# A change to a kernel

A Trainium2 kernel in raw Bass. Each change is traced through the code before it is run; then its result is given, and at the end why.

## The inputs

From the reference program:

~~~python
D_MODEL = 1024
BATCH = 1
SEQ = 256
DEPTH = 4
N_MIXERS = 3
N_A = (DEPTH + 2) // 3
N_B = (DEPTH + 1) // 3
N_C = DEPTH // 3
N_HEADS = 16
HEAD_DIM = D_MODEL // N_HEADS
D_FF = ((8 * D_MODEL // 3 + 127) // 128) * 128
ROPE_THETA = 500000.0
ROT_DIM = HEAD_DIM // 4
Q_BLOCK = 128
EPS = 1e-6
NEG = -1e30
MOBA_BLOCK = 256
MOBA_TOPK = 3
MOBA_Q_CHUNK = 32
MLA_Q_RANK = 384
MLA_KV_RANK = 256
MLA_NOPE = 64
MLA_ROPE = 32
MLA_V = 64
MLA_IN = MLA_Q_RANK + MLA_KV_RANK + MLA_ROPE
DEPTH_2 = 2
H_A = 4
DH_A = 64
W_A = H_A * 2 * DH_A
ROPE_THETA_2 = 10000.0
H_B = 8
N_B_2 = 64
W_B = H_B * N_B_2
R_W = 64
R_A = 64
R_G = 160
RWKV_LN_EPS = 64e-5
H_C = 4
DK_C = 128
DV_C = 128
W_C = H_C * DK_C
HGRN_CHUNK = 32
D_FF_2 = 2816
N_MOD = 9
P_A = 3 * W_A
P_B = 3 * W_B + R_W + R_A + R_G
P_C = 4 * W_C
P_G = 3 * D_MODEL
P_TOTAL = P_A + P_B + P_C + P_G
_drawn_inputs = setup_inputs
def setup_inputs(seed=0):
    out = dict(first_inputs(seed))
    for name, value in second_inputs(seed + 1).items():
        if name != "x":
            out[name + "_2"] = value
    return out
def setup_inputs(seed=0):
    import zlib
    import numpy as np
    out = dict(_drawn_inputs(seed))
    spreads = {}
    factors = {'norm_ffn1': 3.247,
     'norm_ffn2': 3.848,
     'mla_q_norm': 8.0,
     'mla_kv_norm': 8.0,
     'final_norm': 2.759,
     'norm_w_2': 6.021,
     'qk_norm_w_2': 22.105,
     'lambda_qk_2': 5.908,
     'subln_w_2': 200.0,
     'rwkv_w2_2': 4.087,
     'rwkv_a0_2': 8.0,
     'rwkv_k_k_2': 200.0,
     'rwkv_k_a_2': 4.399,
     'rwkv_ln_w_2': 200.0,
     'rwkv_ln_b_2': 200.0,
     'hgrn_lower_bounds_2': 8.0,
     'hgrn_norm_w_2': 37.126}
    for name, (base, spread) in spreads.items():
        noise = np.random.default_rng([zlib.crc32(name.encode()), seed]).standard_normal(out[name].shape)
        drawn = base * np.exp(spread * noise) if base else spread * noise
        out[name] = __import__('jax').numpy.asarray(drawn.astype(out[name].dtype))
    for name, factor in factors.items():
        out[name] = (out[name] * factor).astype(out[name].dtype)
    return out
~~~

## The kernel

This version passes the check below. Parts that the changes do not touch are left out, as marked.

~~~python
import math
from contextlib import ExitStack
import numpy as np
import concourse.bass as bass
from concourse import mybir
F32 = mybir.dt.float32
F32R = mybir.dt.float32r
I32 = mybir.dt.int32
ALU = mybir.AluOpType
ACT = mybir.ActivationFunctionType
AX = mybir.AxisListType
P = 128
D = 1024
KC = D // P
SEQ = 256
NT = SEQ // P
# ... lines 17 to 25 left out
N_PAIRS = N_HEADS // 2
# ... lines 27 to 33 left out
H_A, DH_A = 4, 64
W_A = H_A * 2 * DH_A
H_B, N_B = 8, 64
W_B = H_B * N_B
# ... lines 38 to 44 left out
BC = W_B // P
BLK = 64
LEVELS = [1, 2, 4, 8, 16, 32, 64]
# ... lines 48 to 62 left out
class Step:
    def __init__(self, s, j=None):
        self.s, self.j = s, j
    def n(self, per=1, add=0):
        fixed = per * self.s + add
        return fixed if self.j is None else fixed + self.j * (2 * per)
    def half(self, per, add=0):
        fixed = per * (self.s // 2) + add
        return fixed if self.j is None else fixed + self.j * per
    def plus(self, k):
        return Step(self.s + k, self.j)
    @property
    def odd(self):
        return self.s % 2
class Events:
    def __init__(self, sem, *names):
        self.sem, self.first, self.order = sem, {}, []
        for name, times in names:
            self.first[name] = len(self.order) + 1
            self.order += [name] * times
        self.raised = 0
    def at(self, layer, name, k=0):
        return self.sem, layer * len(self.order) + self.first[name] + k
    def next(self, name):
        assert self.order[self.raised % len(self.order)] == name, (name, self.raised)
        self.raised += 1
        return self.sem, 1
class Counts:
    def __init__(self):
        self.load = 0
        self.ffn = 0
        self.even = 0
        self.odd = 0
# ... lines 96 to 103 left out
        self.sb = 0
        self.lin = 0
# ... lines 106 to 113 left out
        self.first = 0
        self.rows = 0
        self.entries = 0
        self.split = 0
    def dmas(self, w, per):
        first = self.first + (self.first + w.s) % 2
# ... lines 120 to 124 left out
        self.load = self.first = self.first + loads
# ... lines 126 to 134 left out
def program(nc, A, out):
    ctx = ExitStack()
    with ctx:
        def sb(name, shape, dt=F32):
            return ctx.enter_context(nc.sbuf_tensor(name, shape, dt))
        def sem(name):
            return ctx.enter_context(nc.semaphore(name))
        bank = [ctx.enter_context(nc.psum_tensor(f"bank{i}", [P, 512], F32)) for i in range(8)]
        proj_ps = bank[0:2]
        turn_ps = bank[2]
        down_ps = bank[3:7]
        aux_ps = bank[7]
# ... lines 147 to 149 left out
        wproj = [sb_whole(f"wproj{i}", [P, KC * 512]) for i in range(2)]
        wdown = [sb_whole(f"wdown{i}", [P, 2, D]) for i in range(2)]
        xT = sb_whole("xT", [P, KC, SEQ])
# ... lines 153 to 196 left out
        def view(*shape):
            size = int(np.prod(shape))
            at, place[0] = place[0], place[0] + size
            assert place[0] <= ARENA, place[0]
            flat = arena[:, at:at + size]
            names = "abcd"[:len(shape)]
            return flat if len(shape) == 1 else flat.rearrange(
                f"p ({' '.join(names)}) -> p {' '.join(names)}", **dict(zip(names, shape)))
# ... lines 205 to 207 left out
        ident = sb("ident", [P, P])
# ... lines 209 to 266 left out
            return pair_x_hi_parts[c // BC][:, c % BC, :]
        def pair_half(half):
            return slice(half * PAIR_COLS // 2, (half + 1) * PAIR_COLS // 2)
# ... lines 270 to 275 stand in the diff
        mod_acc += [modrow[:].rearrange("p a n -> p (a n)")[:, 2 * D + b * 256:2 * D + (b + 1) * 256]
                    for b in range(MOD_TILES - len(mod_acc))]
# ... lines 278 to 282 left out
        causal_rev = view(NT, SEQ)
        pastneg = view(NT, SEQ)
        grow = view(D)
# ... lines 286 to 291 left out
        rw_r, rw_k, rw_v_, rw_a = (view(BC, SEQ) for _ in range(4))
        rw_kk, rw_p, rw_t0, rw_t1, rw_t2 = (view(BC, SEQ) for _ in range(5))
        rw_xwa, rw_xg1, rw_xg2 = view(SEQ), view(SEQ), view(SEQ)
        kr_all = view(BC, 2, SEQ)
        kh, bh = view(BC, SEQ), view(BC, SEQ)
        k1, b1 = view(BC, SEQ), view(BC, SEQ)
        kr_in = view(BC, 2, P)
        k_end, b_end = view(BC, P), view(BC, P)
        v_tok = view(NT, W_B)
        w_tok, u_neg = view(W_B), view(W_B)
# ... lines 302 to 318 stand in the diff
        h_x = [view(BC, SEQ) for _ in range(2)]
        h_part = [view(8, P), h_t.rearrange("p c s -> p (c s)").rearrange("p (q n) -> p q n", n=P)]
        h_cross = view(4, P)
        h_g = view(NT, W_C)
        h_v = modrow[:, 2, :].rearrange("p (t n) -> p t n", t=NT)
        mla_c = view(NT, MLA_IN)
# ... lines 325 to 330 left out
        proj_done = sem("proj_done")
        d_in = [sem("wdown_in0"), sem("wdown_in1")]
        f_in = [[sem(f"ffn_in{odd}_{half}") for half in range(2)] for odd in range(2)]
        cols_hi, cols_lo = sem("cols_hi"), sem("cols_lo")
        pair_in = [[sem(f"pair_in{odd}_{half}") for half in range(2)] for odd in range(2)]
# ... lines 336 to 355 left out
        ln_ev = sem("ln_ev")
# ... lines 357 to 367 left out
        final_ready = sem("final_ready")
        head_ss, head_rs = sem("head_ss"), sem("head_rs")
# ... lines 370 to 387 stand in the diff
        hg_abs, hg_ln = Events(sem("hgrn_abs"), ("abs", 1)), Events(sem("hgrn_ln"), ("ln", 1))
        hb_abs, hb_ln = Events(sem("hgrn_abs_lb"), ("abs", 1)), Events(sem("hgrn_ln_lb"), ("ln", 1))
        hg_ex = Events(sem("hgrn_exp"), ("ex", n_lv))
        hg_x = Events(sem("hgrn_x"), ("x", n_lv))
        hg_upd = Events(sem("hgrn_upd"), ("upd", n_lv))
        hg_acc = Events(sem("hgrn_acc"), ("acc", n_lv + 1))
        hg_s = Events(sem("hgrn_s"), ("s", n_lv + 1))
        hg_o = Events(sem("hgrn_o"), ("o", n_lv + 1))
        hg_oc = Events(sem("hgrn_oc"), ("oc", 1))
        hg_ss, hg_rs = Events(sem("hgrn_ss"), ("ss", 1)), Events(sem("hgrn_rs"), ("rs", 1))
        hg_out = Events(sem("hgrn_out"), ("out", 1))
        hg_in = Events(sem("hgrn_in"), ("in", 1))
# ... lines 400 to 402 left out
        hy_in = [[sem(f"hybrid_in{which}_{half}") for half in range(2)] for which in range(3)]
        def hybrid_landed(l, b):
            if b in (4, 8, 10):
                return 2, DMA * (3 * l + (4, 8, 10).index(b) + 1)
            if b % 2:
                return 1, DMA * (HYB // 2 * l + b // 2 + 1)
            return 0, DMA * (4 * l + (0, 2, 6, 12).index(b) + 1)
# ... lines 410 to 412 left out
        first_gate = modrow[:, 0, :].rearrange("p (t n) -> p t n", t=NT)
        parts_hi = Events(sem("parts_hi"), ("x", 2), ("o0", 1), ("o1", 1), ("o2", 2), ("y", 4))
# ... lines 415 to 428 left out
        def _(pool):
# ... lines 430 to 432 left out
            nc.gpsimd.affine_select(out=ident[:, :], in_=ident[:, :], compare_op=ALU.not_equal, fill=1.0,
                                    base=0, pattern=[[-1, P]], channel_multiplier=1).then_inc(ident_ready, 1)
# ... lines 435 to 454 left out
            for kb in range(2):
                for kind in range(2):
                    m = prod_mask[:, kb, kind, :]
                    nc.gpsimd.affine_select(out=m, in_=m, compare_op=ALU.is_ge, fill=0.0, base=kind - 1,
                                            pattern=[[1, P]], channel_multiplier=-1)
            for i, m in enumerate(LEVELS):
                nb = P // (2 * m)
                both = lvl[:, i, :].rearrange("p (g h j) -> p g h j", g=nb, h=2)
                nc.gpsimd.memset(both[:, :, 0, :], 0.0)
                half = both[:, :, 1, :]
                nc.gpsimd.affine_select(out=half, in_=half, compare_op=ALU.is_ge, fill=0.0, base=0,
                                        pattern=[[-2 * m, nb], [0, m]], channel_multiplier=1)
# ... lines 467 to 472 stand in the diff
                                    base=P, pattern=[[-P, NT], [-1, SEQ]], channel_multiplier=1)
            nc.gpsimd.affine_select(out=pastneg[:], in_=pastneg[:], compare_op=ALU.is_ge, fill=NEG,
                                    base=P - 1, pattern=[[-P, NT], [-1, SEQ]],
# ... lines 476 to 501 left out
            def mod_part(i):
                first, last = i * MOD_TILES, (i + 1) * MOD_TILES
# ... lines 504 to 545 left out
            for l in range(DEPTH_2):
# ... lines 547 to 554 left out
                    heads_rms(2, 2 * DH_A, EPS)
                for s in range(4 * LV):
                    i, u = divmod(s, 4)
# ... lines 558 to 566 stand in the diff
                pool.wait_ge(*hg_ss.at(l, "ss"))
                power(DK_C, EPS).then_inc(*hg_rs.next("rs"))
                inverse_rms_rows()
        @block.sync
        def _(sp):
            n = Counts()
            def room(st):
                if st.s >= 2:
                    sp.wait_ge(proj_done, st.n(2, -2))
            def ffn(gate, up, down, lead, after=None, small=None, pairs=None):
                def columns(f, w, d, gate=gate, up=up, dst=None, behind_ffn=True):
# ... lines 578 to 584 left out
                    for half in range(2):
                        rows = slice(half * BC, (half + 1) * BC)
# ... lines 587 to 590 left out
                def rows(f, d):
# ... lines 592 to 621 left out
            def heads_in_halves(w_qkv, i, w):
# ... lines 623 to 625 left out
                for half in range(2):
                    chunks = slice(half * BC, (half + 1) * BC)
# ... lines 628 to 657 left out
            def gate_block(l, b, w, lo):
# ... lines 659 to 671 left out
                for half in range(2):
                    chunks = slice(half * kc // 2, (half + 1) * kc // 2)
# ... lines 674 to 680 left out
            def small_loads():
                def row(i, at, vector):
                    rows = vector.shape[0] // P
# ... lines 684 to 739 left out
        def _(pe):
# ... lines 741 to 1266 left out
            def project_half(block, half, banks=proj_ps, free=False):
                w, width = Step(n.load), block[1]
# ... lines 1269 to 1315 left out
            def rwkv(l):
# ... lines 1317 to 1332 left out
                for c in range(BC):
                    dst, cols, g_ps = lora(c)
                    nc.tensor.matmul(g_ps[:, dst], lora_w[:, 1, cols], rw_xg1[:], start=(c % 2 == 0), stop=False,
                                     skip_group_check=True)
# ... lines 1337 to 1340 left out
                last.then_inc(*rw_pe.next("lora"))
# ... lines 1342 to 1347 left out
                def from_state(ps, c, which, start):
                    return nc.tensor.matmul(ps[:, c * P:(c + 1) * P], kr_in[:, c, which, :], state[:, c, :],
                                            start=start and c == 0, stop=not start, skip_group_check=True)
                def of_heads(ps, t, kind, by, start, stop, heads=range(8)):
                    for q in heads:
                        cols = slice(q * N_B, (q + 1) * N_B)
# ... lines 1354 to 1365 stand in the diff
                head_sums((turn_ps, aux_ps)).then_inc(*rw_pe.next("kk_ss"))
                project_f(block_of(3))
                of_v = 2 * n.lin
                pe.wait_ge(ln_ev, of_v - 1)
                token_rows(0, proj_ps[0])
                pe.wait_ge(ln_ev, of_v)
# ... lines 1372 to 1375 left out
                last.then_inc(*rw_pe.next("vtok"))
                token_rows(1, proj_ps[1])
                pe.wait_ge(*rw_v.at(l, "rk"))
                pe.wait_ge(ln_ev, 2 * n.lin)
                head_sums(proj_ps).then_inc(*rw_pe.next("bonus"))
                project_f(HGRN_BLOCKS[1:2], (turn_ps, aux_ps), free=True)
                pe.wait_ge(*rw_act.at(l, "vtok_c"))
                token_rows(0, down_ps[0])
                pe.wait_ge(*rw_v.at(l, "scaled"))
                for c in range(BC):
                    nc.tensor.transpose(down_ps[2][:, c * P:(c + 1) * P], k_end[:, c, :], ident[:, :])
# ... lines 1387 to 1406 stand in the diff
                y_ps = (proj_ps[0], proj_ps[1], turn_ps, aux_ps)
                for u in range(4):
                    pe.wait_ge(*rw_v.at(l, "xt", u))
                    if u == 2:
                        pe.wait_ge(*rw_act.at(l, "wc0"))
# ... lines 1412 to 1467 stand in the diff
                    last = from_state(turn_ps, c, 0, False)
# ... lines 1469 to 1481 stand in the diff
                w_of = {"hi": block_hi(b),
                        "lo": raw_and_lo(b, w.odd)[1][:, 0:kc * 512].rearrange("p (c n) -> p c n", c=kc)}
# ... lines 1484 to 1497 left out
                pe.wait_ge(ln_ev, 2 * n.lin - 1)
                products(0, "hi", "hi", True, False)
                products(0, "lo", "hi", False, False)
                products(0, "hi", "lo", False, True).then_inc(proj_done, 1)
                pe.wait_ge(ln_ev, 2 * n.lin)
# ... lines 1503 to 1506 left out
                products(1, "lo", "hi", False, True).then_inc(proj_done, 1)
                n.loaded(1, 0)
                n.lin += 1
            def hgrn(l):
                def values(i):
                    pe.wait_ge(*hg_acc.at(l, "acc", i))
                    if i == 0:
                        pe.wait_ge(ln_ev, 2 * n.lin)
                    for t in range(NT):
                        for c in range(BC):
                            cols = slice(c * P, (c + 1) * P)
# ... lines 1518 to 1520 left out
                                                        stop=(t == 0 and i == n_lv - 1 and c == BC - 1))
                            elif t == 1:
# ... lines 1523 to 1539 stand in the diff
                turn(BC)
                pe.wait_ge(*hg_in.at(l, "in"))
                pe.wait_ge(*hg_upd.at(l, "upd"))
                for q in range(8):
                    c, toks = q // 2, slice((q % 2) * P, (q % 2 + 1) * P)
                    last = nc.tensor.matmul(down_ps[q // 4][:, (q % 4) * P:(q % 4 + 1) * P], hk[:, c, toks],
                                            hq[:, c, toks], start=True, stop=True)
                last.then_inc(*hg_s.next("s"))
                for i in range(n_lv):
# ... lines 1549 to 1554 stand in the diff
                        for q in range(8):
                            c, toks = q // 2, slice((q % 2) * P, (q % 2 + 1) * P)
                            last = nc.tensor.matmul(banks[q // 4][:, (q % 4) * P:(q % 4 + 1) * P], x[:, c, toks],
# ... lines 1558 to 1565 left out
                pe.wait_ge(*hg_oc.at(l, "oc"))
# ... lines 1567 to 1617 left out
        def _(act):
# ... lines 1619 to 1674 left out
            def ffn(scaled, lead, ffn_next, gain, final=False, besides={}, pairs_next=False):
                def step(k, st, w):
# ... lines 1677 to 1837 left out
            def attend_diff(l):
                pairs, done = H_A, n.diff
                first, loads = n.pair, n.load
# ... lines 1841 to 1939 left out
            def rwkv(l):
# ... lines 1941 to 1945 left out
                def lora_out():
                    act.wait_ge(*rw_pe.at(l, "lora"))
                    w0, a0 = VEC_2["w0"], VEC_2["a0"]
# ... lines 1949 to 1957 left out
                def kk_norm():
# ... lines 1959 to 1962 left out
                    last.then_inc(*rw_act.next("kk_norm"))
# ... lines 1964 to 1972 left out
                act.wait_ge(ln_ev, 2 * n.lin)
                keep(modrow[:, 2, :], proj_ps, range(1))
                act.wait_ge(*rw_pe.at(l, "vtok"))
                for t in range(NT):
                    last = nc.scalar.copy(v_tok[:, t, :], down_ps[t][:, :])
                last.then_inc(*rw_act.next("vtok_c"))
                keep(modrow[:, 2, :], proj_ps, range(1, 2))
                nc.scalar.preload_act_table_set("natural_log_exp_and_others")
                act.wait_ge(*rw_v.at(l, "expo"))
                nc.scalar.activation(kr_all[:, :, 0], kr_all[:, :, 0], ACT.Exp)
                nc.scalar.activation(kr_all[:, :, 1], rw_p, ACT.Exp)
# ... lines 1984 to 1986 left out
                nc.scalar.activation(k_end, k_end, ACT.Exp).then_inc(*rw_act.next("exps"))
                keep(f_raw, (turn_ps, aux_ps), range(2))
                keep(g_raw, (down_ps[0], aux_ps), range(1))
# ... lines 1990 to 2010 stand in the diff
                    act.wait_ge(*rw_pe.at(l, f"o{t}"))
                    nc.scalar.copy(tok[:, t, 0:W_B], proj_ps[t][:, :]).then_inc(*rw_act.next(f"oc{t}"))
            def round_block(l, b, halves=range(2)):
                st = Step(n.load + b)
                kc = BC if b % 2 and b < 12 else KC
                if 2 < b < 12 and b % 2:
                    act.wait_ge(proj_done, 2 * (n.load + b - 2) + 2)
                for half in halves:
                    which, count = hybrid_landed(l, b)
                    act.wait_ge(hy_in[which][half], count)
                    chunks = slice(half * kc // 2, (half + 1) * kc // 2)
                    src = raw_and_lo(b, st.odd)[0][:, 0:kc * 512].rearrange("p (c n) -> p c n", c=kc)
                    nc.scalar.copy(rounded(block_hi(b)[:, chunks, :]), src[:, chunks, :]).then_inc(hy_hi, 1)
            def hgrn(l):
# ... lines 2025 to 2039 left out
                for i, m in enumerate(LEVELS + [P]):
# ... lines 2041 to 2044 left out
                    nc.scalar.activation(e[:, :, 1], f[:, :, 1], ACT.Exp)
                    nc.scalar.activation(e[:, :, 0], g[:, :, 0], ACT.Exp).then_inc(*hg_ex.next("ex"))
                    if i == 0:
# ... lines 2048 to 2054 stand in the diff
                        for half in range(2):
                            chunks = slice(half * BC, (half + 1) * BC)
                            nc.scalar.copy(rounded(xg_hi[:, chunks, :]), xT[:, chunks, :]).then_inc(*parts_hi.next("x"))
                    if i == 2:
                        nc.scalar.copy(rounded(o_hi[0][:]), oT[0][:]).then_inc(*parts_hi.next("o0"))
                    if i == 3:
                        act.wait_ge(*rw_v.at(l, "out"))
                        nc.scalar.copy(rounded(o_hi[1][:]), oT[1][:]).then_inc(*parts_hi.next("o1"))
# ... lines 2063 to 2067 left out
                last.then_inc(*hg_oc.next("oc"))
                nc.scalar.activation(first_gate, first_gate, ACT.Sigmoid).then_inc(first_gate_ready, 1)
            def hybrid(l):
# ... lines 2071 to 2073 left out
                for b in range(0, 12, 2):
                    for t in range(NT if b else 0):
                        if t == 0:
                            act.wait_ge(ln_ev, 2 * (n.lin + b))
                        act.wait_ge(proj_done, 2 * (n.load + b) + 1 + t)
                        nc.scalar.activation(gate[:, t, :], proj_ps[t][:, :], ACT.Sigmoid).then_inc(ln_ev, 1)
# ... lines 2080 to 2092 left out
                for g in range(4):
                    ps, done, seen = ((turn_ps, tr_even, n.even), (aux_ps, tr_odd, n.odd))[g % 2]
# ... lines 2095 to 2104 left out
            def row(i, at, vector):
                rows = vector.shape[0] // P
# ... lines 2107 to 2174 left out
        def _(v):
# ... lines 2176 to 2645 left out
            def rwkv(l):
# ... lines 2647 to 2699 left out
                first = rw_p[:, :, P + BLK - 1:P + BLK].broadcast_to([P, BC, BLK])
# ... lines 2701 to 2703 left out
                V.tensor_tensor(kr_in[:, :, 1, BLK:P], rw_p[:, :, P + BLK:SEQ], first, ALU.add)\
                    .then_inc(*rw_v.next("expo"))
                v.wait_ge(*rw_pe.at(l, "bonus"))
# ... lines 2707 to 2709 left out
                v.wait_ge(*rw_act.at(l, "exps"))
# ... lines 2711 to 2722 left out
                v.sem_inc(*rw_v.next("scaled"))
                q_n = "p q n -> p (q n)"
                for k in range(16):
                    t, q = divmod(k, 8)
                    v.wait_ge(*rw_pe.at(l, "mat", k))
                    V.tensor_tensor(mats(t, q).rearrange(q_n), down_ps[q % 4][:, :],
                                    prod_mask[:].rearrange("p a b n -> p (a b n)"), ALU.mult)\
# ... lines 2730 to 2753 stand in the diff
                v.drain()
                V.tensor_tensor(h_t, h_t, f_in, ALU.max).then_inc(*hg_abs.next("abs"))
                v.wait_ge(*rw_act.at(l, "oc1"))
                o, sq = (tok[:, :, k * W_B:(k + 1) * W_B].rearrange("p t (h d) -> p t h d", d=N_B) for k in range(2))
# ... lines 2758 to 2760 left out
                V.tensor_scalar(ln_ss[:, :], ln_ss[:, :], 1.0 / N_B, None, ALU.mult)
# ... lines 2762 to 2766 left out
                V.tensor_reduce(stats[0], sq, AX.X, ALU.add).then_inc(*rw_v.next("ln_ss"))
                decays(l)
                v.wait_ge(*rw_pool.at(l, "ln_rs"))
                V.tensor_tensor(o, o, stats[1].unsqueeze(3).broadcast_to([P, NT, H_B, N_B]), ALU.mult)\
                    .then_inc(*rw_v.next("ln"))
# ... lines 2772 to 2784 left out
            def rest_of_block(l, b, halves=range(2)):
# ... lines 2786 to 2788 left out
                for half in halves:
                    v.wait_ge(hy_hi, split_count(l, b) + 1 + half)
                    chunks = slice(half * kc // 2, (half + 1) * kc // 2)
                    V.tensor_tensor(rounded(rest[:, chunks, :]), raw[:, chunks, :], block_hi(b)[:, chunks, :],
                                    ALU.subtract).then_inc(hy_lo, 1)
            def hgrn(l):
# ... lines 2795 to 2838 left out
                V.tensor_tensor(rounded(o_lo[0][:]), oT[0][:], o_hi[0][:], ALU.subtract).then_inc(*parts_lo.next("o0"))
# ... lines 2840 to 2846 left out
                for half in range(2):
                    chunks = slice(half * BC, (half + 1) * BC)
# ... lines 2849 to 2854 left out
            def finish_hgrn(l):
                o, _ = hgrn_views()
# ... lines 2857 to 2863 left out
                V.tensor_tensor(rounded(o_lo[1][:]), oT[1][:], o_hi[1][:], ALU.subtract).then_inc(*parts_lo.next("o1"))
# ... lines 2865 to 2876 left out
            def hybrid(l, then):
# ... lines 2878 to 2914 left out
                for g in range(4):
                    if g == 2:
                        rest_of_block(l, 12)
                    ps, copied = ((turn_ps, ev_even), (aux_ps, ev_odd))[g % 2]
# ... lines 2919 to 3040 left out
PAIR_COLS = KC * 384
# ... lines 3042 to 3055 left out
MOD_TILES = DEPTH_2 * N_MOD * D // 256 // MOD_PARTS
# ... lines 3057 to 3063 left out
        part = math.floor(rest * 2.0 ** e) / 2.0 ** e
# ... lines 3065 to 3096 left out
~~~

## The check

Each version is built for the chip and then run in the instruction-level simulator with its race detector on. The run must end, and the outputs must be finite and agree with the reference within bounds. A version can fail by a data race, a semaphore race, a deadlock, NaN or inf, wrong values, a read of memory that it has not written, or a refusal by the build. The simulator fills memory that was never written with NaN and refuses most reads of bytes that still belong to an earlier tile.

## Change 1, to the kernel above

~~~diff
--- before.py
+++ after.py
@@ -270,6 +270,8 @@
         gate = sb("gate", [P, NT, 512])
         lora_w = sb("lora_w", [P, 3, W_B])
         lvl = sb("lvl", [P, len(LEVELS), P])
+        lvl_blocks = sb("lvl_blocks", [P, len(LEVELS) - 1, BLK])
+        ident_blocks = sb("ident_blocks", [P, BLK])
         mod_tile = [mod_zone[:, 0:2 * D].rearrange("p (c n) -> p c n", c=KC),
                     modrow[:].rearrange("p a n -> p (a n)")[:, 0:2 * D].rearrange("p (c n) -> p c n", c=KC)]
         mod_acc = [mod_zone[:, 2 * D + b * 256:2 * D + (b + 1) * 256] for b in range(3 * W_B // 256)]
@@ -302,17 +304,19 @@
         assert place[0] <= ARENA
         place[0] = 0
         mats_first = view(8, 4, P)
-        inv, invT, y_sb, part = ([view(4, P) for _ in range(2)] for _ in range(4))
+        inverses = [view(2, 4, BLK) for _ in range(4)]
+        diag, part = ([view(4, BLK) for _ in range(4)] for _ in range(2))
         kb_tok = view(2, W_B)
         state = view(BC, P)
         place[0] = 9 * BC * SEQ + 3 * SEQ
-        for chains in (inv, invT, y_sb, part):
-            chains += [view(4, P) for _ in range(2)]
+        y_sb = [view(4, BLK) for _ in range(4)]
         late_mats = [x[:].rearrange("p a n -> p (a n)").rearrange("p (q k n) -> p q k n", q=4, k=4) for x in wdown]
         def mats(t, q):
             return mats_first[:, q] if t == 0 else late_mats[q // 4][:, q % 4]
         def chain_mats(u, kind):
             return mats_first[:, 4 * u:4 * u + 4, kind] if u < 2 else late_mats[u - 2][:, :, kind]
+        rows_of = [slice(0, BLK), slice(BLK, P)]
+        solve_ps = (aux_ps, down_ps[1])
         place[0] = 0
         hq, hk, hf, hs = (view(BC, SEQ) for _ in range(4))
         h_t, h_e = view(BC, SEQ), view(BC, SEQ)
@@ -370,18 +374,17 @@
         small_in = sem("small_in")
         shift_part = sem("shift_part")
         tiles = range(NT)
-        LV = len(LEVELS) - 1
+        LV = len(LEVELS) - 2
         rw_v = Events(sem("rwkv_vector"), ("kk_sq", 1), ("rk", 1), ("expo", 1), ("scaled", 1),
-                      ("mats", 16), ("xt", 4), ("x", 4 * LV), ("un0", 1), ("state_c", 1), ("un1", 1),
+                      ("mats", 16), ("xt", 4), ("x", 4 * LV), ("neg0", 2), ("step0", 2), ("un0", 2), ("state_c", 1),
+                      ("neg1", 2), ("step1", 2), ("un1", 2),
                       ("ln_ss", 1), ("ln", 1), ("out", 1))
         rw_pe = Events(sem("rwkv_tensor"), ("lora", 1), ("kk_ss", 1), ("vtok", 1), ("bonus", 1), ("kb_turn", 1),
-                       ("mat", 16), ("w0", 1), ("x0", 4), ("u0", 1), ("state", 1),
-                       ("w1", 1), ("o0", 1), ("u1", 1), ("o1", 1))
+                       ("mat", 16), ("w0", 1), ("x0", 4), ("first0", 2), ("moved0", 2), ("u0", 2), ("state", 1),
+                       ("w1", 1), ("o0", 1), ("first1", 2), ("moved1", 2), ("u1", 2), ("o1", 1))
         rw_y, rw_z = Events(sem("rwkv_y"), ("y", 4 * LV)), Events(sem("rwkv_z"), ("z", 4 * LV))
-        inv_turned = Events(sem("inverse_turned"), ("turn", 4 * (LV - 1)))
-        inv_copied = Events(sem("inverse_copied"), ("copy", 4 * (LV - 1)))
         rw_act = Events(sem("rwkv_scalar"), ("lora_in", 1), ("lora_out", 1), ("kk_norm", 1), ("vtok_c", 1),
-                        ("exps", 1), ("kb_c", 1), ("wc0", 1), ("x0c", 4), ("yc", 4 * LV), ("wc1", 1),
+                        ("exps", 1), ("kb_c", 1), ("diag", 4), ("wc0", 1), ("x0c", 4), ("yc", 4 * LV), ("wc1", 1),
                         ("oc0", 1), ("oc1", 1))
         rw_pool = Events(sem("rwkv_pool"), ("et", 4 * LV), ("ln_rs", 1))
         n_lv = len(LEVELS) + 1
@@ -467,6 +470,12 @@
                 pool.drain()
                 nc.gpsimd.affine_select(out=half, in_=half, compare_op=ALU.is_ge, fill=0.0, base=m - 1,
                                         pattern=[[2 * m, nb], [0, m]], channel_multiplier=-1)
+            pool.drain()
+            for rows in rows_of:
+                nc.gpsimd.tensor_copy(lvl_blocks[rows], lvl[rows, 0:len(LEVELS) - 1, rows])
+                pool.drain()
+                nc.gpsimd.tensor_copy(ident_blocks[rows], ident[rows, rows])
+                pool.drain()
             nc.gpsimd.affine_select(out=causal[:], in_=causal[:], compare_op=ALU.is_ge, fill=NEG,
                                     base=0, pattern=[[P, NT], [-1, SEQ]], channel_multiplier=1)
             nc.gpsimd.affine_select(out=causal_rev[:], in_=causal_rev[:], compare_op=ALU.is_ge, fill=NEG,
@@ -558,9 +567,9 @@
                     if i:
                         pool.wait_ge(*rw_y.at(l, "y", s - 4))
                     else:
-                        pool.wait_ge(*rw_v.at(l, "mats", 8 * (u // 2) + 7))
-                    nc.gpsimd.tensor_tensor(part[u], chain_mats(u, 2),
-                                            lvl[:, i + 1, :].unsqueeze(1).broadcast_to([P, 4, P]),
+                        pool.wait_ge(*rw_act.at(l, "diag", u))
+                    nc.gpsimd.tensor_tensor(part[u], diag[u],
+                                            lvl_blocks[:, i + 1, :].unsqueeze(1).broadcast_to([P, 4, BLK]),
                                             ALU.mult).then_inc(*rw_pool.next("et"))
                 pool.wait_ge(*rw_v.at(l, "ln_ss"))
                 power(N_B, RWKV_LN_EPS).then_inc(*rw_pool.next("ln_rs"))
@@ -1354,12 +1363,32 @@
                         last = nc.tensor.matmul(ps[:, cols], mats(t, q)[:, kind], by[:, cols], start=start and q == 0, stop=stop,
                                                 skip_group_check=True)
                     return last
-                def inverse_times(t):
-                    for q in range(8):
-                        cols = slice(q * N_B, (q + 1) * N_B)
-                        last = nc.tensor.matmul(aux_ps[:, cols], invT[2 * t + q // 4][:, q % 4], w_tok[:, cols],
-                                                start=True, stop=True)
-                    last.then_inc(*rw_pe.next(f"u{t}"))
+                def block_times(t, blk):
+                    name, rows = ("first", "u")[blk], rows_of[blk]
+                    for g in range(2):
+                        if blk:
+                            pe.wait_ge(*rw_v.at(l, f"step{t}", g))
+                        for q in range(4 * g, 4 * g + 4):
+                            cols = slice(q * N_B, (q + 1) * N_B)
+                            at = slice((4 * blk + q % 4) * N_B, (4 * blk + q % 4 + 1) * N_B)
+                            last = nc.tensor.matmul(solve_ps[g][rows, at], inverses[2 * t + g][rows, 0, q % 4, :],
+                                                    w_tok[rows, cols], start=True, stop=True)
+                        last.then_inc(*rw_pe.next(f"{name}{t}"))
+                def first_moved(t):
+                    for g in range(2):
+                        pe.wait_ge(*rw_v.at(l, f"neg{t}", g))
+                        for q in range(4 * g, 4 * g + 4):
+                            cols = slice(q * N_B, (q + 1) * N_B)
+                            at = slice(q % 4 * N_B, (q % 4 + 1) * N_B)
+                            last = nc.tensor.matmul(solve_ps[g][BLK:P, at], mats(t, q)[0:BLK, 2, BLK:P], u_neg[0:BLK, cols],
+                                                    start=True, stop=True)
+                        last.then_inc(*rw_pe.next(f"moved{t}"))
+                def state_part(which, by):
+                    for c in range(BC):
+                        cols = slice(c * P, (c + 1) * P)
+                        last = nc.tensor.matmul(down_ps[0][:, cols], kb_tok[:, which, cols], by[:, cols],
+                                                start=which == 0 and c == 0, stop=which == 1, skip_group_check=True)
+                    return last
                 project_f(block_of(2))
                 pe.wait_ge(*rw_v.at(l, "kk_sq"))
                 pe.wait_ge(*rw_act.at(l, "lora_out"))
@@ -1387,20 +1416,21 @@
                     last = nc.tensor.transpose(down_ps[3][:, c * P:(c + 1) * P], b_end[:, c, :], ident[:, :])
                 last.then_inc(*rw_pe.next("kb_turn"))
                 pe.wait_ge(*rw_act.at(l, "kb_c"))
-                for k in range(16):
+                for k in range(0, 16, 2):
                     t, q = divmod(k, 8)
                     if k >= 4:
-                        pe.wait_ge(*rw_v.at(l, "mats", k - 4))
-                    c, base = q // 2, 64 * (q % 2)
-                    ps = down_ps[q % 4][:, :].rearrange("p (a b n) -> p a b n", a=2, b=2)
-                    rows = slice(base, base + 64)
+                        pe.wait_ge(*rw_v.at(l, "mats", k - 3))
+                    c = q // 2
                     for a, sources in enumerate(((kh, k1), (bh, b1))):
                         for blk, src in enumerate(sources):
                             lo = t * P + blk * BLK
-                            last = nc.tensor.matmul(ps[:, a, :, blk * BLK:(blk + 1) * BLK],
-                                                    src[rows, c, t * P:(t + 1) * P],
-                                                    kr_all[rows, c, :, lo:lo + BLK], start=True, stop=True)
-                    last.then_inc(*rw_pe.next("mat"))
+                            for odd, rows in enumerate(rows_of):
+                                ps = down_ps[(q + odd) % 4][:, :].rearrange("p (a b n) -> p a b n", a=2, b=2)
+                                last = nc.tensor.matmul(ps[:, a, :, blk * BLK:(blk + 1) * BLK],
+                                                        src[rows, c, t * P:(t + 1) * P],
+                                                        kr_all[rows, c, :, lo:lo + BLK], start=True, stop=True)
+                                if (a, blk) == (1, 1):
+                                    last.then_inc(*rw_pe.next("mat"))
                 pe.wait_ge(*rw_v.at(l, "mats", 7))
                 of_heads(turn_ps, 0, 0, v_tok[:, 0], True, True).then_inc(*rw_pe.next("w0"))
                 token_rows(1, aux_ps)
@@ -1412,56 +1442,52 @@
                     if u == 3:
                         pe.wait_ge(ln_ev, 2 * n.lin)
                     for q in range(4):
-                        last = nc.tensor.transpose(y_ps[u][:, q * P:(q + 1) * P], invT[u][:, q, :], ident[:, :])
+                        for rows in rows_of:
+                            last = nc.tensor.matmul(y_ps[u][rows, q * BLK:(q + 1) * BLK], inverses[u][rows, 0, q, :],
+                                                    ident_blocks[rows, :], start=True, stop=True)
                     last.then_inc(*rw_pe.next("x0"))
                 def product_with_inverse(s):
                     i, u = divmod(s, 4)
                     if i:
-                        pe.wait_ge(*inv_copied.at(l, "copy", s - 4))
+                        pe.wait_ge(*rw_v.at(l, "x", s - 4))
                     else:
                         pe.wait_ge(*rw_act.at(l, "x0c", u))
                     pe.wait_ge(*rw_pool.at(l, "et", s))
                     for q in range(4):
-                        last = nc.tensor.matmul(y_ps[u][:, q * P:(q + 1) * P], part[u][:, q, :], inv[u][:, q, :],
-                                                start=True, stop=True)
+                        for rows in rows_of:
+                            last = nc.tensor.matmul(y_ps[u][rows, q * BLK:(q + 1) * BLK], part[u][rows, q, :],
+                                                    inverses[u][rows, 1, q, :], start=True, stop=True)
                     last.then_inc(*rw_y.next("y"))
                 def corrections(s):
                     i, u = divmod(s, 4)
                     pe.wait_ge(*rw_act.at(l, "yc", s))
-                    if s >= 2:
-                        pe.wait_ge(*rw_v.at(l, "x", s - 2))
                     for q in range(4):
-                        last = nc.tensor.matmul(down_ps[s % 2][:, q * P:(q + 1) * P], y_sb[u][:, q, :],
-                                                invT[u][:, q, :], start=True, stop=True)
+                        for rows in rows_of:
+                            last = nc.tensor.matmul(down_ps[u][rows, q * BLK:(q + 1) * BLK], y_sb[u][rows, q, :],
+                                                    inverses[u][rows, 0, q, :], start=True, stop=True)
+                    if i < LV - 1:
+                        for q in range(4):
+                            for rows in rows_of:
+                                last = nc.tensor.matmul(down_ps[u][rows, (4 + q) * BLK:(5 + q) * BLK],
+                                                        inverses[u][rows, 0, q, :], y_sb[u][rows, q, :],
+                                                        start=True, stop=True)
                     last.then_inc(*rw_z.next("z"))
-                def turn_inverse(s):
-                    pe.wait_ge(*rw_v.at(l, "x", s))
-                    if s >= 2:
-                        pe.wait_ge(*inv_copied.at(l, "copy", s - 2))
-                    for q in range(4):
-                        last = nc.tensor.transpose(down_ps[2 + s % 2][:, q * P:(q + 1) * P], invT[s % 4][:, q, :],
-                                                   ident[:, :])
-                    last.then_inc(*inv_turned.next("turn"))
                 product_with_inverse(0)
                 product_with_inverse(1)
                 for s in range(4 * LV):
                     corrections(s)
-                    if 1 <= s <= 4 * (LV - 1):
-                        turn_inverse(s - 1)
                     if s + 2 < 4 * LV:
                         product_with_inverse(s + 2)
                 pe.wait_ge(*rw_v.at(l, "x", 4 * (LV - 1) + 1))
-                inverse_times(0)
+                block_times(0, 0)
                 of_heads(turn_ps, 1, 0, v_tok[:, 1], True, False)
-                pe.wait_ge(*rw_v.at(l, "un0"))
-                for c in range(BC):
-                    cols = slice(c * P, (c + 1) * P)
-                    nc.tensor.matmul(down_ps[0][:, cols], kb_tok[:, 0, cols], v_tok[:, 0, cols], start=True,
-                                     stop=False)
-                    last = nc.tensor.matmul(down_ps[0][:, cols], kb_tok[:, 1, cols], u_neg[:, cols],
-                                            start=False, stop=True)
-                last.then_inc(*rw_pe.next("state"))
+                first_moved(0)
                 of_heads(proj_ps[0], 0, 1, v_tok[:, 0], True, False)
+                block_times(0, 1)
+                state_part(0, v_tok[:, 0])
+                of_heads(proj_ps[1], 1, 1, v_tok[:, 1], True, False)
+                pe.wait_ge(*rw_v.at(l, "un0", 1))
+                state_part(1, u_neg).then_inc(*rw_pe.next("state"))
                 of_heads(proj_ps[0], 0, 3, u_neg, False, True, range(4))
                 pe.wait_ge(*rw_v.at(l, "state_c"))
                 for c in range(BC):
@@ -1469,13 +1495,27 @@
                 last.then_inc(*rw_pe.next("w1"))
                 of_heads(proj_ps[0], 0, 3, u_neg, False, True, range(4, 8)).then_inc(*rw_pe.next("o0"))
                 for c in range(BC):
-                    from_state(proj_ps[1], c, 1, True)
+                    from_state(proj_ps[1], c, 1, False)
                 pe.wait_ge(*rw_v.at(l, "x", 4 * (LV - 1) + 3))
                 pe.wait_ge(*rw_act.at(l, "wc1"))
-                inverse_times(1)
-                of_heads(proj_ps[1], 1, 1, v_tok[:, 1], False, False)
-                pe.wait_ge(*rw_v.at(l, "un1"))
+                block_times(1, 0)
+                first_gate_rows(l, 0, down_ps[3], range(0, 3))
+                first_moved(1)
+                first_gate_rows(l, 0, down_ps[3], range(3, 6))
+                block_times(1, 1)
+                first_gate_rows(l, 0, down_ps[3], range(6, 8))
+                pe.wait_ge(*rw_v.at(l, "un1", 1))
                 of_heads(proj_ps[1], 1, 3, u_neg, False, True).then_inc(*rw_pe.next("o1"))
+            def first_gate_rows(l, t, ps, chunks=range(KC)):
+                which, count = hybrid_landed(l, 0)
+                rhs = wproj[Step(n.load).odd][:, :].rearrange("p (c n) -> p c n", c=KC)
+                for c in chunks:
+                    if t == 0 and c % (KC // 2) == 0:
+                        pe.wait_ge(hy_in[which][c // (KC // 2)], count)
+                    last = nc.tensor.matmul(ps[:, :], xT[:, c, t * P:(t + 1) * P], rhs[:, c, :],
+                                            start=(c == 0), stop=(c == KC - 1), skip_group_check=True)
+                if chunks[-1] == KC - 1:
+                    last.then_inc(proj_done, 1)
             def split_linear(l, b, x, w_x, kc, mid=None):
                 w = Step(n.load)
                 x_of = dict(zip(("hi", "lo"), x))
@@ -1523,17 +1563,8 @@
                                 last = nc.tensor.matmul(proj_ps[t][:, cols], h_cross[:, c, :], h_v[:, 0, cols],
                                                         start=False, stop=(c == BC - 1))
                     last.then_inc(*hg_o.next("o"))
-                w = Step(n.load)
-                which, count = hybrid_landed(l, 0)
-                rhs = wproj[w.odd][:, :].rearrange("p (c n) -> p c n", c=KC)
-                for t in range(NT):
-                    pe.wait_ge(*rw_act.at(l, f"oc{t}"))
-                    for c in range(KC):
-                        if t == 0 and c % (KC // 2) == 0:
-                            pe.wait_ge(hy_in[which][c // (KC // 2)], count)
-                        last = nc.tensor.matmul(proj_ps[t][:, :], xT[:, c, t * P:(t + 1) * P], rhs[:, c, :],
-                                                start=(c == 0), stop=(c == KC - 1))
-                    last.then_inc(proj_done, 1)
+                pe.wait_ge(*rw_act.at(l, "oc0"))
+                first_gate_rows(l, 1, proj_ps[0])
                 n.loaded(1, 0)
                 n.lin += 1
                 pe.wait_ge(*rw_v.at(l, "ln"))
@@ -1549,6 +1580,8 @@
                     pe.wait_ge(*hg_x.at(l, "x", i))
                     if i >= 1:
                         pe.wait_ge(*hg_acc.at(l, "acc", i - 1))
+                    if i == 0:
+                        pe.wait_ge(ln_ev, 2 * n.lin - 1)
                     x = h_x[i % 2]
                     banks = down_ps[2:4] if i % 2 == 0 else down_ps[0:2]
                     if i < len(LEVELS):
@@ -1990,21 +2023,23 @@
                 act.wait_ge(*rw_pe.at(l, "kb_turn"))
                 nc.scalar.copy(kb_tok[:, 0], down_ps[2][:, :])
                 nc.scalar.copy(kb_tok[:, 1], down_ps[3][:, :]).then_inc(*rw_act.next("kb_c"))
+                for u in range(4):
+                    act.wait_ge(*rw_v.at(l, "mats", 4 * u + 3))
+                    for rows in rows_of:
+                        last = nc.scalar.copy(diag[u][rows], chain_mats(u, 2)[rows, :, rows])
+                    last.then_inc(*rw_act.next("diag"))
                 act.wait_ge(*rw_pe.at(l, "w0"))
                 nc.scalar.copy(w_tok, turn_ps[:, :]).then_inc(*rw_act.next("wc0"))
                 keep(g_raw, (down_ps[0], aux_ps), range(1, 2))
                 y_ps = (proj_ps[0], proj_ps[1], turn_ps, aux_ps)
                 for u in range(4):
                     act.wait_ge(*rw_pe.at(l, "x0", u))
-                    nc.scalar.copy(inv[u].rearrange("p q n -> p (q n)"), y_ps[u][:, :]).then_inc(*rw_act.next("x0c"))
+                    nc.scalar.copy(inverses[u][:, 1].rearrange("p q n -> p (q n)"),
+                                   y_ps[u][:, 0:4 * BLK]).then_inc(*rw_act.next("x0c"))
                 for s in range(4 * LV):
-                    if 3 <= s < 4 * (LV - 1) + 3:
-                        act.wait_ge(*inv_turned.at(l, "turn", s - 3))
-                        nc.scalar.copy(inv[(s - 3) % 4].rearrange("p q n -> p (q n)"),
-                                       down_ps[2 + (s - 3) % 2][:, :]).then_inc(*inv_copied.next("copy"))
                     act.wait_ge(*rw_y.at(l, "y", s))
                     nc.scalar.copy(y_sb[s % 4].rearrange("p q n -> p (q n)"),
-                                   y_ps[s % 4][:, :]).then_inc(*rw_act.next("yc"))
+                                   y_ps[s % 4][:, 0:4 * BLK]).then_inc(*rw_act.next("yc"))
                 act.wait_ge(*rw_pe.at(l, "w1"))
                 nc.scalar.copy(w_tok, turn_ps[:, :]).then_inc(*rw_act.next("wc1"))
                 for t in range(NT):
@@ -2048,7 +2083,7 @@
                         act.drain()
                         for t in range(NT):
                             act.wait_ge(proj_done, 2 * n.load + 1 + t)
-                            nc.scalar.copy(first_gate[:, t, :], proj_ps[t][:, :]).then_inc(ln_ev, 1)
+                            nc.scalar.copy(first_gate[:, t, :], (down_ps[3], proj_ps[0])[t][:, :]).then_inc(ln_ev, 1)
                         copy_odd(BC, lambda c: vec[:, 1 + l, w + c:w + c + 1],
                                  lambda c: vec[:, 1 + l, b_at + c:b_at + c + 1], oT[1])
                     if i == 1:
@@ -2730,24 +2765,39 @@
                         .then_inc(*rw_v.next("mats"))
                 v.drain()
                 for u in range(4):
-                    V.tensor_tensor(invT[u], chain_mats(u, 2), lvl[:, 0, :].unsqueeze(1).broadcast_to([P, 4, P]),
+                    v.wait_ge(*rw_act.at(l, "diag", u))
+                    V.tensor_tensor(inverses[u][:, 0], diag[u], lvl_blocks[:, 0, :].unsqueeze(1).broadcast_to([P, 4, BLK]),
                                     ALU.mult)
                 v.drain()
                 for u in range(4):
-                    V.tensor_tensor(invT[u], ident[:, :].unsqueeze(1).broadcast_to([P, 4, P]), invT[u],
-                                    ALU.subtract).then_inc(*rw_v.next("xt"))
+                    V.tensor_tensor(inverses[u][:, 0], ident_blocks[:, :].unsqueeze(1).broadcast_to([P, 4, BLK]),
+                                    inverses[u][:, 0], ALU.subtract).then_inc(*rw_v.next("xt"))
                 for s in range(4 * LV):
                     v.wait_ge(*rw_z.at(l, "z", s))
-                    x = invT[s % 4].rearrange(q_n)
-                    V.tensor_tensor(x, x, down_ps[s % 2][:, :], ALU.subtract).then_inc(*rw_v.next("x"))
+                    width = (2 if s < 4 * (LV - 1) else 1) * 4 * BLK
+                    x = inverses[s % 4].rearrange("p w q n -> p (w q n)")[:, 0:width]
+                    V.tensor_tensor(x, x, down_ps[s % 4][:, 0:width], ALU.subtract).then_inc(*rw_v.next("x"))
+                first, second = rows_of
                 for t in range(NT):
                     if t == 1:
                         v.wait_ge(*rw_pe.at(l, "state"))
                         V.tensor_tensor(state, down_ps[0][:, :].rearrange("p (c n) -> p c n", n=P),
                                         headsum[:, :].unsqueeze(1).broadcast_to([P, BC, P]), ALU.mult)\
                             .then_inc(*rw_v.next("state_c"))
-                    v.wait_ge(*rw_pe.at(l, f"u{t}"))
-                    V.tensor_scalar(u_neg, aux_ps[:, :], -1.0, None, ALU.mult).then_inc(*rw_v.next(f"un{t}"))
+                    groups = [slice(4 * g * N_B, 4 * (g + 1) * N_B) for g in range(2)]
+                    low, high = slice(0, 4 * N_B), slice(4 * N_B, 8 * N_B)
+                    for g, cols in enumerate(groups):
+                        v.wait_ge(*rw_pe.at(l, f"first{t}", g))
+                        V.tensor_scalar(u_neg[first, cols], solve_ps[g][first, low], -1.0, None,
+                                        ALU.mult).then_inc(*rw_v.next(f"neg{t}"))
+                    for g, cols in enumerate(groups):
+                        v.wait_ge(*rw_pe.at(l, f"moved{t}", g))
+                        V.tensor_tensor(w_tok[second, cols], w_tok[second, cols], solve_ps[g][second, low],
+                                        ALU.add).then_inc(*rw_v.next(f"step{t}"))
+                    for g, cols in enumerate(groups):
+                        v.wait_ge(*rw_pe.at(l, f"u{t}", g))
+                        V.tensor_scalar(u_neg[second, cols], solve_ps[g][second, high], -1.0, None,
+                                        ALU.mult).then_inc(*rw_v.next(f"un{t}"))
                 v.wait_ge(ln_ev, 2 * (n.lin + 3))
                 f_in = f_raw.rearrange("p (c s) -> p c s", c=BC)
                 V.tensor_scalar(h_t, f_in, -1.0, None, ALU.mult)
~~~

### Trace

1. Hunks in order.
- Adds SBUF `lvl_blocks` [P,6,64] and `ident_blocks` [P,64].
- Arena: `inverses` 4×(2,4,64), `diag`, `part` and `y_sb` 4×(4,64); adds `rows_of` and `solve_ps = (aux_ps, down_ps[1])`.
- `LV` goes from 6 to 5; new events neg/step/un, first/moved/u and diag; the turn and copy events go.
- Pool fills the block tables; `part` is now formed from `diag`.
- PE: `block_times`, `first_moved`, `state_part`, `first_gate_rows`; mats loop in pairs; inverse by matmul on 64-row halves; reordered tail; new `ln_ev` wait in `hgrn`.
- ACT: diag copies, narrower copies, `first_gate` read from `down_ps[3]` and `proj_ps[0]`.
- Vector: block inverse and the two-block solve.

2. Arena, in floats per partition. `mats_first` 0..4096, `inverses` to 6144, `diag` to 7168, `part` to 8192, `kb_tok` to 9216, `state` to 9728. The old layout summed to 4096+4096+1024+512 = 9728, so `kb_tok` and `state` do not move.
`y_sb` starts at 9·1024+768 = 9984, the `kr_all` region, and ends at 11008. Its first write follows `y`, which PE raises after all its `kr_all` matmuls. `diag` overlays old `rw_t0`; its copy waits `mats` 4u+3, raised on Vector after `scaled`.
New SBUF is 1536+256 = 1792 bytes per partition. The total cannot be formed from the printed lines.

3. Pool tables. `pool.drain()` stands before the copies and after each. Source and destination start on the same partition, 0 or 64. `ident` is written earlier on Pool, ahead of that drain. Vector reads `lvl_blocks` far later; the start-up wait that covers `lvl` is left out. Index `i+1` runs 1..5, inside six entries.

4. Event order. PE raises first0×2, moved0×2, u0×2, state, w1, o0, first1, moved1, u1, o1, as declared. ACT raises kb_c, diag×4, wc0. Vector raises neg, step, un, state_c, neg, step, un. All `next` asserts hold.
Deadlock? ACT diag u=3 waits `mats` 15, which needs PE `mat` 15. The PE loop waits only on `mats` k−3. PE's `token_rows(1, aux_ps)` comes after the loop and needs nothing from ACT's later `keep`. No cycle forms.

5. Mats loop. k=4 waits `mats` 1, which frees banks 0 and 1; k=6 waits `mats` 3; k=14 waits `mats` 11 (q=3), which frees banks 2 and 3. At (a,blk)=(1,1), odd 0 raises `mat` k and odd 1 raises k+1, matching Vector's `down_ps[q % 4]`. The two row halves go to different banks.

6. Do the row halves collide in the inverse loops? Rows 0:64 write partitions 0:64 and rows 64:128 write partitions 64:128 of one bank. The Trainium skill, "PSUM — Partial Sum Buffer", states that a collision between row tiles is raised for one bank and quadrant, and that pairs of two different engines on different quadrants ran clean. These writes sit in quadrants 0–1 against 2–3. It also quotes the vendor's stricter whole-bank wording for row tiles, so some risk stays.
`first_moved` contracts over partitions 0:64 into 64:128. It follows the `neg` wait, so the earlier block matmuls of that bank are complete. `block_times(t,1)` waits `step`, which follows `moved`.

7. Removed wait `x` s−2 in `corrections`. The bank is now `down_ps[u]`, reused at s+4. `corrections(s)` waits yc s ← y s ← `product_with_inverse(s)` waits `x` s−4, the Vector read of that bank. For s<4, `down_ps[0]` was last read by ACT's first `keep(g_raw…)` and by Vector's mats reads. Both precede x0c/yc or `xt`.
`y_ps[u]` rewrite at s: x(s−4) ← z ← yc(s−4). `y_sb` rewrite follows y s, which comes after z(s−4) on PE. `part` rewrite waits y(s−4).

8. `block_times(0,0)` waits `x` 17. It writes `down_ps[1]`, last read by x 17 (u=1), and reads `inverses[0..1]`, final at x 16 and 17. It writes `aux_ps`, which is `y_ps[3]`, read by ACT yc 19; `corrections(19)` waited on that just before. `w_tok` comes from wc0, before x0c.
`state_part(0)` writes `down_ps[0]`, read by x 16, already covered. `of_heads(proj_ps[1],…)` follows yc 17. `turn_ps` follows yc 18.

9. Solve banks against Vector. first: PE g0 into aux, Vector reads aux while PE writes `down_ps[1]`. moved g waits `neg` g, the read of that bank. u g waits `step` g. For t=1, `block_times(1,0)` follows PE's wait on un0,1, the last read of both banks.
`u_neg` rewrite: neg1 waits first1, raised after `o0` and `state_part(1)` on PE. `w_tok`: wc1 waits w1, after u0; step1 waits moved1, after PE's wc1 wait. In `step`, the SBUF and PSUM inputs both start at partition 64.

10. Accumulation bits. `state_part` starts once at c=0, clearing the bank. Chunks 1–3 then overwrite and which=1 adds. `proj_ps[1]` starts at `of_heads(…1,1, True)` q=0, then `from_state(…False)` and kind 3 add. `down_ps[3]` starts at c=0, and no other write enters that bank between its three pieces.

11. Mathematics, with N the stored kind 2, N[j,i] for j<i, used as lhsT. Slot 0 is X=I−N∘lvl0 and slot 1 is Xᵀ, made by matmul with `ident_blocks`. y = partᵀXᵀ. The slot 0 correction is yᵀX = X·part·X. The slot 1 correction is Xᵀ·partᵀ·Xᵀ, its transpose. Levels 1..32 complete the 64-blocks.
Solve: u1 = X1ᵀw1; moved = N[0:64,64:128]ᵀ(−u1); w2 += moved; u2 = X2ᵀw2. This is forward substitution with the right sign. The last level updates slot 0 only, the only slot read afterwards.

12. First gate. The `down_ps[3]` write follows the wait on `x` 19, its last read. `n.load` is unchanged between the end of `rwkv` and `hgrn`, since `n.loaded` follows the t=1 call. `proj_done` rises in order t=0, t=1. t=1 goes into `proj_ps[0]` after oc0.
Later writers: level i=0 uses `down_ps[2:4]` and now waits `ln_ev` 2·lin−1, the t=0 copy. The "s" matmuls use `down_ps[0:2]` after the wait on `ln`, past un1. `values(0)` waits `ln_ev` 2·lin, which also follows oc1 on ACT.
ACT makes that copy at i==0, after `ex` 0 and before anything that needs PE's level 0, so the new wait is met. Whether the earlier weight DMA for block 0 can arrive by then depends on `gate_block`, which is left out; its slot was last used by projections finished early in `rwkv`.

13. Weighing. No printed line gives a certain fault. The riskiest new access is the early `first_gate_rows` write and later reuse of `down_ps[3]`. It is closed by `pe.wait_ge(*rw_v.at(l, "x", 4 * (LV - 1) + 3))` before and `pe.wait_ge(ln_ev, 2 * n.lin - 1)` after. Possible faults remain in two row tiles sharing a bank (step 6) and in SBUF space. The forecast is a pass.

Verdict before the run: it passes the check (chance of passing: 73 in 100).

### Result

The version passed the check. It also gave the right result on a Trainium2 chip.

## Why change 1 passed

A near version failed with a data race:

~~~text
PsumBankConflict: PSUM bank conflict (core 0): DVE READ(bank7) and the earlier PE WRITE(bank7) both use PSUM bank 7, partitions 0-31, and nothing orders them: the earlier instruction is PE instruction #10863 and engine DVE is only synchronized with PE instructions through #10859.
Prior Instruction I-12916 :  PE Matmult out=[dt.float32@bank7_set+448:[[512, 64], [1, 64]]] in=[dt.float32@arena_set+19648:[[20224, 64], [1, 64]], dt.float32@arena_set+4800:[[20224, 64], [1, 64]]] start_tensor_calc=True stop_tensor_calc=True tile_size=(64, 64) tile_position=(0, 0)  update:S[rwkv_tensor]++1
[cut]
~~~

From that version to this one (the hunks that bear on the fault; 3 others are left out):

~~~diff
--- before.py
+++ after.py
@@ -317,4 +317,5 @@
             return mats_first[:, 4 * u:4 * u + 4, kind] if u < 2 else late_mats[u - 2][:, :, kind]
         rows_of = [slice(0, BLK), slice(BLK, P)]
+        solve_ps = (aux_ps, down_ps[1])
         place[0] = 0
         hq, hk, hf, hs = (view(BC, SEQ) for _ in range(4))
@@ -1370,6 +1371,7 @@
                         for q in range(4 * g, 4 * g + 4):
                             cols = slice(q * N_B, (q + 1) * N_B)
-                            last = nc.tensor.matmul(aux_ps[rows, cols], inverses[2 * t + g][rows, 0, q % 4, :], x[rows, cols],
-                                                    start=True, stop=True)
+                            at = slice((4 * blk + q % 4) * N_B, (4 * blk + q % 4 + 1) * N_B)
+                            last = nc.tensor.matmul(solve_ps[g][rows, at], inverses[2 * t + g][rows, 0, q % 4, :],
+                                                    w_tok[rows, cols], start=True, stop=True)
                         last.then_inc(*rw_pe.next(f"{name}{t}"))
                 def first_moved(t):
@@ -1378,5 +1380,6 @@
                         for q in range(4 * g, 4 * g + 4):
                             cols = slice(q * N_B, (q + 1) * N_B)
-                            last = nc.tensor.matmul(down_ps[1][BLK:P, cols], mats(t, q)[0:BLK, 2, BLK:P], u_neg[0:BLK, cols],
+                            at = slice(q % 4 * N_B, (q % 4 + 1) * N_B)
+                            last = nc.tensor.matmul(solve_ps[g][BLK:P, at], mats(t, q)[0:BLK, 2, BLK:P], u_neg[0:BLK, cols],
                                                     start=True, stop=True)
                         last.then_inc(*rw_pe.next(f"moved{t}"))
@@ -2783,15 +2786,16 @@
                             .then_inc(*rw_v.next("state_c"))
                     groups = [slice(4 * g * N_B, 4 * (g + 1) * N_B) for g in range(2)]
+                    low, high = slice(0, 4 * N_B), slice(4 * N_B, 8 * N_B)
                     for g, cols in enumerate(groups):
                         v.wait_ge(*rw_pe.at(l, f"first{t}", g))
-                        V.tensor_scalar(u_neg[first, cols], aux_ps[first, cols], -1.0, None,
+                        V.tensor_scalar(u_neg[first, cols], solve_ps[g][first, low], -1.0, None,
                                         ALU.mult).then_inc(*rw_v.next(f"neg{t}"))
                     for g, cols in enumerate(groups):
                         v.wait_ge(*rw_pe.at(l, f"moved{t}", g))
-                        V.tensor_tensor(w_tok[second, cols], w_tok[second, cols], down_ps[1][second, cols],
+                        V.tensor_tensor(w_tok[second, cols], w_tok[second, cols], solve_ps[g][second, low],
                                         ALU.add).then_inc(*rw_v.next(f"step{t}"))
                     for g, cols in enumerate(groups):
                         v.wait_ge(*rw_pe.at(l, f"u{t}", g))
-                        V.tensor_scalar(u_neg[second, cols], aux_ps[second, cols], -1.0, None,
+                        V.tensor_scalar(u_neg[second, cols], solve_ps[g][second, high], -1.0, None,
                                         ALU.mult).then_inc(*rw_v.next(f"un{t}"))
                 v.wait_ge(ln_ev, 2 * (n.lin + 3))
~~~

The weakest place was the two-group solve. VectorE starts reading group 0 after `first{t}` g=0, while TensorE goes on to group 1 with no wait in between. `solve_ps = (aux_ps, down_ps[1])` gives each group its own bank. Each later TensorE write into a bank waits for VectorE's last read of it, through `pe.wait_ge(*rw_v.at(l, f"neg{t}", g))` and then `step`; the writes for t=1 come after the wait on `un0`.

The deciding rule comes from the Trainium skill, "PSUM — Partial Sum Buffer": two engines on one bank and quadrant collide even at different columns, so the guard must go by bank and quadrant, not by column. The message applies the same rule.

In the near version both groups wrote `aux_ps[rows, cols]`, and `aux_ps` is `bank[7]`. I-12916 writes `bank7_set+448`, 64 columns wide at tile (0, 0). That is q=7 (7·64 = 448), the last group 1 matmul of `block_times` with blk 0, and it raises `rwkv_tensor`. DVE is synchronized only through #10859, four instructions before #10863, which matches group 1's four matmuls. The message names the reader only as DVE READ(bank7); it is likely the g=0 `V.tensor_scalar(u_neg[first, cols], aux_ps[first, cols], ...)`. It reads columns 0..256 against writes at 256..512, in the same quadrants.

The near version's `first_moved` shared `down_ps[1]` between the groups in the same way; no message shows that conflict.

The trace in hindsight. The forecast was right. Step 9 decided it: one bank per group, with each rewrite behind `neg`, `step` or `un0`. Step 1 lists `un` and `u` among the new events, though both existed and only their counts rise from one to two; Step 13 ranked `down_ps[3]` as the riskiest access, but the near version broke at the solve banks.

Steps 2 (SBUF total), 3 (start-up wait for `lvl_blocks`), 4 (`token_rows`) and 12 (`gate_block`) rested on left-out lines. The pass settles space, those waits and deadlock. For step 6's doubt about row tiles sharing a bank, the simulator accepted them and one chip run gave right values, which does not prove every timing.

To carry over. When a matmul stage is split into groups so that VectorE reads one group while TensorE writes the next, check that the groups land in different PSUM banks or quadrants, since disjoint columns of one bank do not separate them. Check also that each rewrite of a bank waits for that bank's last read.
